# A change to a kernel

A Trainium2 kernel in raw Bass. Each change is traced through the code before it is run; then its result is given, and at the end why.

## The inputs

From the reference program:

~~~python
D_MODEL = 1024
BATCH = 1
SEQ = 256
DEPTH = 2
CHUNK = 64
N_MIXERS = 3
ALPHA = (2.0 * DEPTH) ** 0.25
BETA = (8.0 * DEPTH) ** -0.25
LN_EPS = 1e-5
RMS_EPS = 1e-6
SC_WIDTH = 3
MLA_HEADS = 8
QK_NOPE = 128
QK_ROPE = 64
V_HEAD = 128
Q_LORA = 3 * D_MODEL // 8
KV_LORA = D_MODEL // 4
ROPE_THETA = 10000.0
Q_BLOCK = 128
CONF_WIDTH = 31
D_FF = 4 * D_MODEL
N_A = len(range(0, DEPTH, N_MIXERS))
N_B = len(range(1, DEPTH, N_MIXERS))
N_C = len(range(2, DEPTH, N_MIXERS))
DEPTH_2 = 1
LEFT_CHUNKS = 8
BAND = LEFT_CHUNKS + 1
EPS = 1e-5
D_FF_2 = 2816
SSD_HEADS = 16
SSD_HEAD_DIM = 64
SSD_INNER = SSD_HEADS * SSD_HEAD_DIM
SSD_GROUPS = 2
SSD_STATE = 128
CONV_WIDTH = 4
CONV_DIM = SSD_INNER + 2 * SSD_GROUPS * SSD_STATE
ATT_HEADS = 8
ATT_HEAD_DIM = 64
ATT_INNER = ATT_HEADS * ATT_HEAD_DIM
MAX_REL = 256
MIX_WIDTH = SSD_INNER + ATT_INNER
PROJ_DIM = SSD_INNER + CONV_DIM + SSD_HEADS + 3 * ATT_INNER
_drawn_inputs = setup_inputs
def setup_inputs(seed=0):
    out = dict(first_inputs(seed))
    for name, value in second_inputs(seed + 1).items():
        if name != "x":
            out[name + "_2"] = value
    return out
def setup_inputs(seed=0):
    import zlib
    import numpy as np
    out = dict(_drawn_inputs(seed))
    spreads = {}
    factors = {'mla_g_q': 8.0,
     'mla_g_kv': 8.0,
     'ffn1_norm_2': 5.394,
     'mix_norm_2': 2.936,
     'conv_b_2': 15.315,
     'ssd_norm_2': 27.529,
     'rel_bias_2': 26.563,
     'ffn2_norm_2': 23.028,
     'final_norm_2': 22.773,
     'd_skip_2': 46.108}
    for name, (base, spread) in spreads.items():
        noise = np.random.default_rng([zlib.crc32(name.encode()), seed]).standard_normal(out[name].shape)
        drawn = base * np.exp(spread * noise) if base else spread * noise
        out[name] = __import__('jax').numpy.asarray(drawn.astype(out[name].dtype))
    for name, factor in factors.items():
        out[name] = (out[name] * factor).astype(out[name].dtype)
    return out
~~~

## The kernel

This version passes the check below. Parts that the changes do not touch are left out, as marked.

~~~python
from contextlib import ExitStack
import numpy as np
import concourse.bass as bass
from concourse import mybir
F32 = mybir.dt.float32
F32R = mybir.dt.float32r
BF16 = mybir.dt.bfloat16
ACT = mybir.ActivationFunctionType
ALU = mybir.AluOpType
AX_X = mybir.AxisListType.X
P = 128
TOKENS = 256
TILES = TOKENS // P
D = 1024
KD = D // P
HALF = 512
CHUNK_F = 256
CT = CHUNK_F // P
RING = 4
SLAB = 2048
# ... lines 21 to 45 left out
ROW_SC, ROW_XBC, ROW_XBC_B = 0, SC_TAPS * KD, SC_TAPS * KD + XBC_TAPS * XT
# ... lines 47 to 49 left out
def shape_constants():
    c = np.zeros((P, C_ALL), np.float32)
# ... lines 52 to 64 left out
def two_blocks(nc, t, consts, out):
    FF_CHUNKS = D_FF // CHUNK_F
    SG_CHUNKS = D_FF_2 // CHUNK_F
    SC_CHUNKS = D // CHUNK_F
    N_SC = 4 * SC_CHUNKS
    N_FF = 2 * FF_CHUNKS
    N_MLA = 4 + 4 + 2 + 4
    N_SG = 3 * SG_CHUNKS
# ... lines 73 to 78 stand in the diff
    S_HY = S_SG[0] + N_SG
    N_SLABS = S_SG[1] + N_SG
    width = [SLAB] * N_SLABS
    loads = [1] * N_SLABS
    for s in S_SG:
        loads[s] = loads[s + 1] = 2
    DQ, KV, UQ, UK, UV, WO = S_MLA, S_MLA + 2, S_MLA + 4, S_MLA + 8, S_MLA + 9, S_MLA + 10
# ... lines 86 to 95 left out
    VDT_K = (range(0, 3), range(3, 6), range(6, KD))
# ... lines 97 to 102 left out
    with ExitStack() as ctx:
# ... lines 104 to 107 left out
        raw = sb("raw", [P, RING, SLAB])
        weight_hi = sb("weight_hi", [P, RING, SLAB], F32R)
        weight_lo = sb("weight_lo", [P, RING, SLAB], F32R)
        x_tok = sb("x_tok", [P, TILES, D])
        normed = sb("normed", [P, TILES, D])
        x_parts = sb("x_parts", [P, KD, 2, TOKENS], F32R)
        xh, xl = x_parts[:, :, 0, :], x_parts[:, :, 1, :]
# ... lines 115 to 120 left out
        gain = sb("gain", [P, D])
        bias = sb("bias", [P, D])
        gain2 = sb("gain2", [P, D])
# ... lines 124 to 126 left out
        zeros = sb("zeros", [P, HALF], BF16)
# ... lines 128 to 137 left out
        acc = ctx.enter_context(nc.psum_tensor("acc", [P, 4, HALF], F32))
        up_banks = ctx.enter_context(nc.psum_tensor("up", [P, 4, HALF], F32))
        up = [up_banks[:, i, :] for i in range(4)]
        ident = cst[:, C_ID:C_ID + P]
        tri = cst[:, C_TRI:C_TRI + P]
        after = cst[:, C_AFTER:C_AFTER + P]
# ... lines 144 to 171 left out
        xdt = take(TILES * D, TILES, D)
        xdt_end = take(D)
# ... lines 174 to 189 left out
        first_landed, first_hi, first_lo = sem("first_landed"), sem("first_hi"), sem("first_lo")
        x_landed = [sem(f"x_landed{i}") for i in range(TILES)]
        landed = [sem(f"landed{i}") for i in range(RING)]
        hi_done, lo_done, slab_used = sem("hi_done"), sem("lo_done"), sem("slab_used")
# ... lines 194 to 203 left out
        turned, operand_high, operand_low, acc_part, seeded = (
            sem("turned"), sem("operand_high"), sem("operand_low"), sem("acc_part"), sem("seeded"))
        fresh = Sems("fresh", "sum act hidden turned hi")
        sc = Sems("sc", "c_copied ch_made conv0 y_made y_hi chunk")
        mlp = Sems("mlp", "small_out summed squared hidden_hi chunk")
        glu = Sems("glu", "small_out summed gate hidden hidden_hi chunk")
# ... lines 210 to 214 left out
        def up_view(w):
            return w.rearrange("(k p) n -> p k n", p=P)
        def up_chunks(w):
            return w.rearrange("(k p) (c f) -> p k c f", p=P, f=CHUNK_F)
        def down_chunks(w):
            return w.rearrange("(c j p) n -> p c j n", p=P, j=CT)
        def spread(v, n):
# ... lines 222 to 227 stand in the diff
            return up_banks[:, b:b + CT, TOKENS:HALF]
        def pair(a):
            return a.rearrange("p (f n) -> p f n", f=CT)
        def heads(a, n=8):
            return a.rearrange("p (h d) -> p h d", h=n)
        def per_head(a, n=8):
            return a.unsqueeze(2).to_broadcast([P, n, SSD_HD])
# ... lines 235 to 242 left out
        def _(sp):
            def load(m, dst, src):
                sp.dma_start(dst, src).then_inc(landed[m % RING], 16)
            def place_free(m):
                if m >= RING:
                    sp.wait_ge(lo_done, m - RING + 1)
            sp.dma_start(cst[:, 0:C_TRI], consts[:, 0:C_TRI]).then_inc(ident_landed, 16)
            for tile in range(TILES):
                sp.dma_start(x_tok[:, tile, :], t["x"][0, tile * P:(tile + 1) * P, :]).then_inc(x_landed[tile], 16)
# ... lines 252 to 271 stand in the diff
                first = up_view(t["ff_w1"][i])
                s = S_FF[i]
                for j in range(2):
                    place_free(s + j)
                    load(s + j, raw3(s + j, 4, HALF), first[:, 4 * j:4 * j + 4, 0:HALF])
                place_free(s + 2)
                load(s + 2, raw3(s + 2, KD, CHUNK_F), w1[:, :, 2, :])
                with sp.Fori(0, MLP_PASSES) as it:
                    for j in range(4):
                        sp.wait_ge(lo_done, 4 * it + (s + 3 + j - RING + 1))
                        chunk = 2 * it + (0, 3, 1, 4)[j]
                        slot = (s + 3 + j) % RING
                        if j % 2:
                            sp.dma_start(raw3(slot, KD, CHUNK_F), w1[:, :, bass.ds(chunk, 1), :])\
                              .then_inc(landed[slot], 16)
                        else:
                            sp.dma_start(raw3(slot, CT, D), w2[:, bass.ds(chunk, 1), :, :])\
                              .then_inc(landed[slot], 16)
                e = s + N_FF - 5
                for j, c in enumerate((4, 1, 3, 2, 1)):
                    place_free(e + j)
                    if j == 1:
                        load(e + j, raw3(e + j, KD, CHUNK_F), w1[:, :, FF_CHUNKS - c, :])
                    else:
                        load(e + j, raw3(e + j, CT, D), w2[:, FF_CHUNKS - c, :, :])
            def glu_weights(i):
# ... lines 298 to 301 left out
                for j in range(2):
                    place_free(s + j)
                    dst = raw3(s + j, 4, HALF)
                    for a, w in enumerate((wg, wu)):
                        load(s + j, dst[:, :, a * CHUNK_F:(a + 1) * CHUNK_F], w[:, 4 * j:4 * j + 4, 0, :])
                place_free(s + 2)
                load(s + 2, raw3(s + 2, KD, CHUNK_F), wg[:, :, 1, :])
                with sp.Fori(0, GLU_PASSES) as it:
                    for j in range(12):
                        sp.wait_ge(lo_done, 12 * it + (s + 3 + j - RING + 1))
                        slot = (s + 3 + j) % RING
                        c = 4 * it + j // 3
                        if j % 3 == 1:
                            sp.dma_start(raw3(slot, CT, D), wd[:, bass.ds(c, 1), :, :]).then_inc(landed[slot], 16)
                        else:
                            sp.dma_start(raw3(slot, KD, CHUNK_F), (wu, wg)[j % 3 // 2][:, :, bass.ds(c + 1 + j % 3 // 2, 1), :])\
                              .then_inc(landed[slot], 16)
                e = s + N_SG - 6
                for j, (w, c) in enumerate(((wu, 2), (wd, 3), (wg, 1), (wu, 1), (wd, 2), (wd, 1))):
                    place_free(e + j)
                    dst = raw3(e + j, CT, D) if w is wd else raw3(e + j, KD, CHUNK_F)
                    load(e + j, dst, w[:, SG_CHUNKS - c, :, :] if w is wd else w[:, :, SG_CHUNKS - c, :])
            mlp_weights(0)
            w = up_view(t["mla_w_dq"][0])
            for j in range(2):
                place_free(DQ + j)
                load(DQ + j, raw3(DQ + j, 4, Q_LORA), w[:, 4 * j:4 * j + 4, :])
            w = up_view(t["mla_w_dkv"][0])
            for j in range(2):
                place_free(KV + j)
                dst = raw3(KV + j, 4, KV_COLS)
                load(KV + j, dst[:, :, 0:KV_LORA + ROPE], w[:, 4 * j:4 * j + 4, :])
                load(KV + j, dst[:, :, KV_LORA + ROPE:], w[:, 4 * j:4 * j + 4, KV_LORA:])
            w = up_view(t["mla_w_uq"][0]).rearrange("p k (h c) -> p k h c", h=HEADS)
            for j in range(4):
                place_free(UQ + j)
                dst = raw3(UQ + j, KQ, UQ_COLS)
                for h in range(2):
                    load(UQ + j, dst[:, :, h * NOPE:(h + 1) * NOPE], w[:, :, 2 * j + h, 0:NOPE])
                    r0 = 2 * NOPE + h * ROPE
                    load(UQ + j, dst[:, :, r0:r0 + ROPE], w[:, :, 2 * j + h, NOPE:])
            for m, name in ((UK, "mla_w_uk"), (UV, "mla_w_uv")):
                place_free(m)
                load(m, raw3(m, KKV, D), t[name][0].rearrange("(k p) h d -> p k (h d)", p=P))
            w = down_chunks(t["mla_w_o"][0])
            for j in range(4):
                place_free(WO + j)
                load(WO + j, raw3(WO + j, CT, D), w[:, j, :, :])
# ... lines 350 to 352 left out
            for j, ks in enumerate(VDT_K):
                place_free(HV + j)
                dst = raw3(HV + j, len(ks), VDT)
                load(HV + j, dst[:, :, 0:ATT_INNER], w[:, ks[0]:ks[-1] + 1, V0:V0 + ATT_INNER])
                load(HV + j, dst[:, :, ATT_INNER:], w[:, ks[0]:ks[-1] + 1, DT0:DT0 + SSD_HEADS])
            for s, f0, n in ((HX, XBC0, 6), (HQK, Q0, 4), (HZ, Z0, 4)):
                for j in range(n):
                    place_free(s + j)
                    load(s + j, raw3(s + j, KD, CHUNK_F), w[:, :, f0 + j * CHUNK_F:f0 + (j + 1) * CHUNK_F])
            w = down_chunks(t["w_out_2"][0])
            for j in range(6):
                place_free(HWO + j)
                load(HWO + j, raw3(HWO + j, CT, D), w[:, (4, 5, 0, 1, 2, 3)[j], :, :])
            glu_weights(1)
            for n in range(2 * TILES):
                tile, c = n // 2, slice(n % 2 * HALF, (n % 2 + 1) * HALF)
                sp.wait_ge(norm[7]["tok"], n + 1)
                sp.dma_start(out[0, tile * P:(tile + 1) * P, c], normed[:, tile, c]).then_inc(out_landed, 16)
            sp.wait_ge(out_landed, 32 * TILES)
        @block.gpsimd
        def _(pool):
# ... lines 374 to 378 left out
            nc.gpsimd.memset(zeros[:, :], 0.0).then_inc(zeros_ready, 1)
# ... lines 380 to 427 left out
            norm_rows(5, (gain[:, :], t["mix_norm_2"][0], D))
            pool.dma_start(gain2[:, :], spread(t["ssd_norm_2"][0], D)).then_inc(hy["rows"], 16)
# ... lines 430 to 434 left out
            norm_rows(6, (gain[:, :], t["ffn2_norm_2"][0], D))
# ... lines 436 to 464 left out
            norm_rows(7, (gain[:, :], t["final_norm_2"], D))
            rms_root(7, 4.0 * RMS_EPS)
        @block.scalar
        def _(act):
# ... lines 469 to 473 left out
            def copy(dst, src, **kw):
                return nc.scalar.activation(dst, src, ACT.Copy, **kw)
            def round_slab(m):
                if m >= N_SLABS:
                    return
                act.wait_ge(landed[m % RING], landed_at[m])
                if m >= RING:
                    act.wait_ge(slab_used, m - RING + 1)
                copy(weight_hi[:, m % RING, 0:width[m]], raw[:, m % RING, 0:width[m]]).then_inc(hi_done, 1)
            def round_slab_at(m, off):
                act.wait_ge(landed[m % RING], off * (16 // RING) + landed_at[m])
                act.wait_ge(slab_used, off + (m - RING + 1))
                copy(weight_hi[:, m % RING, 0:width[m]], raw[:, m % RING, 0:width[m]]).then_inc(hi_done, 1)
            def operand_hi(b, between=()):
                for g in range(4):
                    tile, h = g // 2, g % 2
                    act.wait_ge(turned, 4 * b + g + 1)
                    copy(xh[:, 4 * h:4 * h + 4, tile * P:(tile + 1) * P],
                         up[g][:, :].rearrange("p (k n) -> p k n", k=4)).then_inc(operand_high, 1)
                    if g == 1:
                        for m in between:
                            round_slab(m)
            def seed(n, src_ready, factor):
                tile, h = n // 2, n % 2
                act.wait_ge(*src_ready)
                copy(acc[:, n, :], x_tok[:, tile, h * HALF:(h + 1) * HALF], scale=factor).then_inc(seeded, 1)
            def acc_squares(b, last, keep):
                for n in range(2 * TILES):
# ... lines 502 to 504 left out
                    else:
                        act.wait_ge(slab_used, last + 1)
                    nc.scalar.activation(normed[:, tile, h * HALF:(h + 1) * HALF], acc[:, n, :], ACT.Square,
                                         scale=float(D) ** -0.5, accum_out=mean_sq[:, tile, h:h + 1])\
                        .then_inc(norm[b]["squares"], 1)
                    if keep and h:
                        for m in (n - 1, n):
                            copy(x_tok[:, tile, (m % 2) * HALF:(m % 2 + 1) * HALF], acc[:, m, :], scale=0.5)\
                                .then_inc(norm[b]["resid"], 1)
            def mean_squares(b):
                for n in range(2 * TILES):
                    tile, h = n // 2, n % 2
                    c = slice(h * HALF, (h + 1) * HALF)
                    act.wait_ge(norm[b]["resid"], n + 1)
                    nc.scalar.activation(normed[:, tile, c], x_tok[:, tile, c], ACT.Square, scale=float(D) ** -0.5,
# ... lines 520 to 532 stand in the diff
                    if c == 1:
                        for n in range(2 * TILES):
                            seed(n, (x_landed[n // 2], 16), ALPHA)
                    if c:
                        act.wait_ge(sc["ch_made"], c)
                    copy(tmp_a[:, :], up[1][:, :]).then_inc(sc["c_copied"], 1)
                    round_slab(m + 1 + RING)
                    if c == 0:
                        act.wait_ge(cols_turned, 1)
                        copy(cols[:, :], up[3][:, 0:ROWS]).then_inc(cols_ready, 1)
                        act.wait_ge(cols_ready, 1)
                    act.wait_ge(sc["ch_made"], c + 1)
                    if c:
                        act.wait_ge(sc["y_made"], c)
                    for f in range(CT):
                        tap = cols[:, ROW_SC + (SC_TAPS - 1) * KD + CT * c + f:][:, 0:1]
# ... lines 549 to 563 stand in the diff
                        act.wait_ge(fresh["sum"], n + 1)
                    else:
                        act.wait_ge(slab_used, s + 2)
                    nc.scalar.activation((tmp_a, tmp_b)[tile][:, 0:k * P], acc[:, tile, 0:k * P], func)\
                        .then_inc(fresh["act"], 1)
                    round_slab(s + 3 + tile)
                    if tile == 0:
                        seed(2, src_ready, factor)
                        seed(3, src_ready, factor)
                for tile in range(TILES):
                    act.wait_ge(fresh["turned"], TILES * n + tile + 1)
                    copy(hh[:, 0:k, tile * P:(tile + 1) * P], up[2 + tile][:, 0:k * P].rearrange("p (f n) -> p f n", f=k))\
# ... lines 576 to 578 left out
                round_slab(s + 5)
            def mlp_part(i, b):
                s, q, before = S_FF[i], mlp, i * (FF_CHUNKS - 2)
                def small_out(par):
                    copy(pair(tmp_a[:, :]), small_part(2 * par)).then_inc(q["small_out"], 1)
                def hidden_hi(par):
                    copy(hh[:, CT * par:CT * par + CT, :], pair(tmp_c[:, :])).then_inc(q["hidden_hi"], 1)
                first_chunks(i, s, 4, ACT.Relu, (norm[b]["tok"], 2 * TILES), ALPHA)
                act.wait_ge(slab_used, s + 3)
                small_out(0)
                round_slab(s + 6)
                with act.Fori(0, MLP_PASSES) as it:
                    for j in range(4):
# ... lines 592 to 597 left out
                        else:
                            act.wait_ge(slab_used, 4 * it + (n + 1))
# ... lines 600 to 603 left out
                round_slab(n + RING)
                act.wait_ge(q["squared"], before + FF_CHUNKS - 3)
                hidden_hi(0)
                act.wait_ge(slab_used, n + 2)
                act.wait_ge(q["summed"], before + FF_CHUNKS - 3)
                small_out(1)
                round_slab(n + 1 + RING)
                act.wait_ge(slab_used, n + 3)
                act.wait_ge(q["squared"], before + FF_CHUNKS - 2)
                hidden_hi(1)
                round_slab(n + 2 + RING)
            def glu_part(i, b):
                s, q, before = S_SG[i], glu, i * (SG_CHUNKS - 1)
                def small_out(dst, b):
                    copy(pair(dst[:, :]), small_part(b)).then_inc(q["small_out"], 1)
                def gate():
                    nc.scalar.activation(tmp_c[:, :], tmp_a[:, :], ACT.Silu).then_inc(q["gate"], 1)
                def hidden_hi(par):
                    copy(hh[:, CT * par:CT * par + CT, :], pair(tmp_d[:, :])).then_inc(q["hidden_hi"], 1)
                first_chunks(2 + i, s, CT, ACT.Silu, (norm[b]["resid"], 2 * TILES), 2.0)
                act.wait_ge(slab_used, s + 3)
                small_out(tmp_a, 0)
                round_slab(s + 6)
                act.wait_ge(q["summed"], 2 * before + 1)
                gate()
                def chunk(off, c, j, rounded):
                    n = s + 3 + j
                    act.wait_ge(slab_used, off + (n + 1))
                    small_out(tmp_b, 2)
                    rounded(n + RING)
                    act.wait_ge(q["hidden"], c + (before + 1))
                    hidden_hi((c_par(j) + 1) % 2)
                    rounded(n + 1 + RING)
                def next_gate(off, c, j, rounded):
                    n = s + 3 + j
                    act.wait_ge(slab_used, off + (n + 3))
# ... lines 640 to 645 left out
                with act.Fori(0, GLU_PASSES) as it:
                    for j in range(0, 12, 3):
                        rounded = lambda m: round_slab_at(m, 12 * it)
                        chunk(12 * it, 4 * it + j // 3, j, rounded)
                        next_gate(12 * it, 4 * it + j // 3, j, rounded)
                c, j = SG_CHUNKS - 3, 12 * GLU_PASSES
                chunk(0, c, j, round_slab)
                next_gate(0, c, j, round_slab)
                n = s + N_SG - 3
                act.wait_ge(slab_used, n + 1)
                small_out(tmp_b, 2)
                round_slab(n + RING)
                act.wait_ge(q["hidden"], before + SG_CHUNKS - 1)
# ... lines 659 to 662 left out
            act.wait_ge(slab_used, DQ + 2)
# ... lines 664 to 680 left out
            act.wait_ge(slab_used, KV + 2)
            copy(pe_raw[:, 0, :], up[0][:, 0:TOKENS]).then_inc(mla["pe"], 1)
# ... lines 683 to 685 left out
            for j in range(4):
                act.wait_ge(slab_used, UQ + j + 1)
                if j:
                    act.wait_ge(mla["rotated"], j)
                copy(pe_raw[:, (j + 1) % 2, :], up[2 + j % 2][:, 0:TOKENS]).then_inc(mla["pe"], 1)
# ... lines 691 to 694 left out
            for j in range(4):
                if j < 3:
                    act.wait_ge(mla["k_ps"], j + 1)
                else:
                    act.wait_ge(slab_used, UK + 1)
# ... lines 700 to 703 left out
            act.wait_ge(slab_used, UV + 1)
            copy(v_a[:, 0, :].rearrange("p (h n) -> p h n", h=2), acc[:, 0:2, :]).then_inc(mla["v0"], 1)
            def attention(i, scale, prob, s_tile, t_bank, o_hi, o_tiles, lag):
                q = att[i]
                def step(h):
# ... lines 709 to 719 left out
                    if 1 <= h <= HEADS:
# ... lines 721 to 724 left out
                        copy(prob_t[:, g % 2, :], t_bank[:, 0:384]).then_inc(q["t_out"], 1)
                    if h >= lag:
# ... lines 727 to 729 left out
                        copy(o_hi(dst), src).then_inc(q["o_hi"], 1)
# ... lines 731 to 748 left out
            for tile in range(TILES):
                act.wait_ge(slab_used, HV + 3)
                copy(v_b[:, tile, 0:VDT // 2], acc[:, 2 * tile, 0:VDT // 2]).then_inc(hy["v_out"], 1)
# ... lines 752 to 763 left out
            for j in range(6):
                act.wait_ge(slab_used, HX + j + 1)
# ... lines 766 to 778 left out
            def keys_queries(j):
                act.wait_ge(slab_used, HQK + j + 1)
# ... lines 781 to 788 left out
            for g in range(4):
                act.wait_ge(hy["xs_ps"], g + 1)
                copy(y_tok[:, g // 2, g % 2 * HALF:(g % 2 + 1) * HALF], acc[:, g, :]).then_inc(hy["xs_out"], 1)
            keys_queries(1)
            for g in range(SSD_GROUPS):
                act.wait_ge(hy["cb_ps"], g + 1)
                copy(cb_off[:, g, :], up[g][:, P:2 * P]).then_inc(hy["cb_act"], 1)
# ... lines 796 to 799 left out
            for p in range(4):
# ... lines 801 to 810 left out
                act.wait_ge(slab_used, HZ + p + 1)
# ... lines 812 to 819 left out
            round_slab(HZ + 3 + RING)
            for tile in range(TILES):
                act.wait_ge(hy["y_gated"], 1 + tile)
                nc.scalar.activation(z_gate[tile][:, :], y_tok[:, tile, :], ACT.Square, scale=float(D) ** -0.5,
                                     accum_out=sumsq[:, 2 + tile:3 + tile]).then_inc(hy["sumsq"], 1)
            round_slab(HWO + RING)
            for g in range(4):
                act.wait_ge(hy["y_ps_t"], g + 1)
                copy(xh[:, 4 * (g % 2):4 * (g % 2) + 4, (g // 2) * P:(g // 2 + 1) * P],
                     up[g][:, :].rearrange("p (k n) -> p k n", k=4)).then_inc(hy["y_hi"], 1)
            for j in (1, 2, 3):
                round_slab(HWO + j + RING)
# ... lines 832 to 836 left out
        def _(dve):
# ... lines 838 to 843 left out
            def rest(dst, whole, high):
                return vec.tensor_tensor(dst, whole, high.bitcast(F32), ALU.subtract)
            def split_slab(m):
                if m >= N_SLABS:
                    return
                dve.wait_ge(hi_done, m + 1)
                w = width[m]
                rest(weight_lo[:, m % RING, 0:w], raw[:, m % RING, 0:w], weight_hi[:, m % RING, 0:w])\
                    .then_inc(lo_done, 1)
            def split_slab_at(m, off):
                dve.wait_ge(hi_done, off + (m + 1))
                w = width[m]
                rest(weight_lo[:, m % RING, 0:w], raw[:, m % RING, 0:w], weight_hi[:, m % RING, 0:w])\
                    .then_inc(lo_done, 1)
            def halves(a):
                return a.rearrange("p (h n) -> p h n", h=2)
            def operand_lo(b, tiles=range(TILES)):
                for tile in tiles:
                    for h in range(2):
                        g = 2 * tile + h
                        dve.wait_ge(operand_high, 4 * b + g + 1)
                        rest(xl[:, 4 * h:4 * h + 4, tile * P:(tile + 1) * P],
                             up[g][:, :].rearrange("p (k n) -> p k n", k=4),
                             xh[:, 4 * h:4 * h + 4, tile * P:(tile + 1) * P]).then_inc(operand_low, 1)
            def product_done(b, tile, h, last):
# ... lines 869 to 872 left out
                else:
                    dve.wait_ge(slab_used, last + 1)
            HALVES = (slice(0, HALF), slice(HALF, D))
# ... lines 876 to 903 left out
            def rms_norm(b, row, roots_before, rows_landed, tiles=range(TILES), of_acc=False):
                for tile in tiles:
                    dve.wait_ge(norm[b]["rstd"], roots_before + tile + 1)
                    dve.wait_ge(norm[b]["rows"], rows_landed)
                    if b == 5:
                        dve.wait_ge(norm[b]["resid"], 2 * tile + 2)
                    for h, c in enumerate(HALVES):
                        src = acc[:, 2 * tile + h, :] if of_acc else x_tok[:, tile, c]
                        vec.scalar_tensor_tensor(normed[:, tile, c], src, rstd[:, 2 + tile:3 + tile],
# ... lines 913 to 921 stand in the diff
            for c in range(SC_CHUNKS):
                split_slab(m + RING)
                split_slab(m + 1 + RING)
                dve.wait_ge(slab_used, m + 3)
                dve.wait_ge(sc["c_copied"], c + 1)
                vec.tensor_tensor(tmp_b[:, :], up[2][:, :], tmp_a[:, :], ALU.mult).then_inc(sc["ch_made"], 1)
                if c == 0:
                    dve.wait_ge(cols_ready, 1)
                dve.wait_ge(sc["conv0"], CT * (c + 1))
                for back in (1, 2):
                    for f in range(CT):
                        o = f * TOKENS
                        row = ROW_SC + (SC_TAPS - 1 - back) * KD + CT * c + f
                        ins = vec.scalar_tensor_tensor(
                            tmp_c[:, o + back:o + TOKENS], tmp_b[:, o:o + TOKENS - back], cols[:, row:row + 1],
                            tmp_c[:, o + back:o + TOKENS], ALU.mult, ALU.add)
# ... lines 938 to 952 stand in the diff
                return rest(hl[:, CT * par:CT * par + CT, :], pair(whole[:, :]), hh[:, CT * par:CT * par + CT, :])
            def first_chunks(n, s, k, both, ready):
                split_slab(s + 2)
                for tile in range(TILES):
                    dve.wait_ge(fresh["act"], TILES * n + tile + 1)
                    a = (tmp_a, tmp_b)[tile][:, 0:k * P]
                    b = acc[:, tile, k * P:2 * k * P] if both else a
                    vec.tensor_tensor((tmp_c, tmp_d)[tile][:, 0:k * P], a, b, ALU.mult).then_inc(fresh["hidden"], 1)
                    split_slab(s + 3 + tile)
                for tile in range(TILES):
                    dve.wait_ge(fresh["hi"], TILES * n + tile + 1)
                    rest(hl[:, 0:k, tile * P:(tile + 1) * P], up[2 + tile][:, 0:k * P].rearrange("p (f n) -> p f n", f=k),
                         hh[:, 0:k, tile * P:(tile + 1) * P]).then_inc(ready, 1)
                split_slab(s + 5)
            def mlp_part(i):
# ... lines 968 to 974 left out
                first_chunks(i, s, 4, False, q["chunk"])
# ... lines 976 to 978 left out
                with dve.Fori(0, MLP_PASSES) as it:
                    for j in range(4):
                        n = s + 3 + j
                        par = j // 2
                        if j % 2 == 0:
                            dve.wait_ge(q["hidden_hi"], 2 * it + (before + 1 + par))
                            hidden_lo(par, tmp_c).then_inc(q["chunk"], 1)
# ... lines 986 to 991 left out
                hidden_lo(0, tmp_c).then_inc(q["chunk"], 1)
# ... lines 993 to 997 left out
                hidden_lo(1, tmp_c).then_inc(q["chunk"], 1)
                split_slab(n + 2 + RING)
            def glu_part(i):
# ... lines 1001 to 1004 left out
                def gated(c):
                    dve.wait_ge(q["gate"], c)
                    dve.wait_ge(q["summed"], 2 * c)
                    vec.tensor_tensor(tmp_d[:, :], tmp_b[:, :], tmp_c[:, :], ALU.mult).then_inc(q["hidden"], 1)
                first_chunks(2 + i, s, CT, True, q["chunk"])
                summed(2 * before + 1, 0, tmp_a)
                split_slab(s + 6)
                def chunk(c, j, split):
# ... lines 1013 to 1018 left out
                    hidden_lo(par, tmp_d).then_inc(q["chunk"], 1)
# ... lines 1020 to 1024 left out
                with dve.Fori(0, GLU_PASSES) as it:
                    for j in range(0, 12, 3):
                        split = lambda m: split_slab_at(m, 12 * it)
                        chunk(4 * it + j // 3, j, split)
                        next_gate(4 * it + j // 3, j, split)
                c, j = SG_CHUNKS - 3, 12 * GLU_PASSES
                chunk(c, j, split_slab)
                next_gate(c, j, split_slab)
                chunk(c + 1, j + 3, split_slab)
# ... lines 1034 to 1057 left out
            for g, (k, n) in enumerate(((0, 2), (2, 1), (3, 2))):
                dve.wait_ge(mla["t_hi"], g + 1)
                rest(xl[:, k:k + n, :], up[1 + g][:, 0:n * TOKENS].rearrange("p (k n) -> p k n", k=n),
                     xh[:, k:k + n, :]).then_inc(mla["t_lo"], 1)
# ... lines 1062 to 1070 left out
            dve.wait_ge(slab_used, UV + 1)
# ... lines 1072 to 1084 left out
            def attention(i, scale, prob, s_bank, row_max, o_part, o_lo, o_hi, lag, late=False):
                q = att[i]
                def step(h, between=None):
# ... lines 1088 to 1101 left out
                    for g in range(max(h - lag - (late and h == HEADS), 0), h - lag + (not late or h != HEADS - 1)):
                        dve.wait_ge(q["o_hi"], g + 1)
                        dst, src = o_part(g)
                        rest(o_lo(dst), src, o_hi(dst)).then_inc(q["o_lo"], 1)
# ... lines 1106 to 1126 left out
            dve.wait_ge(slab_used, HV + 3)
# ... lines 1128 to 1252 left out
            for g in range(4):
                tile, f = g // 2, g % 2
                dve.wait_ge(hy["y_hi"], g + 1)
                rest(xl[:, 4 * f:4 * f + 4, tile * P:(tile + 1) * P], up[g][:, :].rearrange("p (k n) -> p k n", k=4),
                     xh[:, 4 * f:4 * f + 4, tile * P:(tile + 1) * P]).then_inc(hy["y_lo"], 1)
# ... lines 1258 to 1265 left out
        def _(pe):
            mm = nc.tensor.matmul
            def weights(m, off=0):
                pe.wait_ge(lo_done, off + (m + 1))
            def up_block(dst, m, col, step, k_tiles, x_tile=0, w_tile=0, first=True, last=True):
                for k in range(k_tiles):
                    c = (w_tile + k) * step + col
                    w_h = weight_hi[:, m % RING, c:c + P]
                    w_l = weight_lo[:, m % RING, c:c + P]
                    mm(dst, w_h, xh[:, x_tile + k, :], start=first and k == 0, stop=False)
# ... lines 1276 to 1301 stand in the diff
                    if f and between:
                        between()
                    bank = up[b + f]
                    w_h, w_l = [[w[:, m % RING, k * CHUNK_F + f * P:k * CHUNK_F + f * P + P] for k in range(KD)]
                                for w in (weight_hi, weight_lo)]
                    for k in range(KD):
                        mm(bank.rearrange("p (a n) -> p a n", a=2), w_h[k], x_parts[:, k, :, :], start=k == 0,
                           stop=k == KD - 1, skip_group_check=True)
                    for k in range(KD):
                        ins = mm(bank[:, 0:TOKENS], w_l[k], xh[:, k, :], start=False, stop=k == KD - 1,
                                 skip_group_check=True)
                ins.then_inc(slab_used, 1)
            def token_block(dst, s_h, s_l, w_h, w_l, first, last):
                open_group = dict(skip_group_check=True)
                for d, h, l in zip(dst, w_h, w_l):
                    mm(d, s_h, h, start=first, stop=False, **open_group)
                    mm(d, s_h, l, start=False, stop=False, **open_group)
                for d, h in zip(dst, w_h):
                    ins = mm(d, s_l, h, start=False, stop=last, **open_group)
                return ins
            def down_block(m, s_h, s_l, j, tile, halves, first, last):
                cut = slice(tile * P, (tile + 1) * P)
                c = [slice(j * D + h * HALF, j * D + (h + 1) * HALF) for h in halves]
                return token_block([acc[:, 2 * tile + h, :] for h in halves], s_h(j)[:, cut], s_l(j)[:, cut],
                                   [weight_hi[:, m % RING, x] for x in c], [weight_lo[:, m % RING, x] for x in c],
                                   first, last)
            def down_product(m, s_h, s_l, k_tiles, between=None):
                for j in range(k_tiles):
                    if j and between:
                        between()
                    for tile in range(TILES):
                        ins = down_block(m, s_h, s_l, j, tile, (0, 1), False, False)
                ins.then_inc(slab_used, 1)
            def last_products(b, k_tiles, slabs):
                for tile, halves in ((0, (0, 1)), (1, (0,)), (1, (1,))):
                    for n, (m, s_h, s_l, ready) in enumerate(slabs):
                        if tile == 0:
                            weights(m)
# ... lines 1340 to 1342 left out
                        if tile and halves == (1,):
                            ins.then_inc(slab_used, 1)
                    if halves != (1,):
                        ins.then_inc(acc_part, 1)
            def hidden(par, j0=0):
                return (lambda j: hh[:, CT * par + j0 + j, :]), (lambda j: hl[:, CT * par + j0 + j, :])
            def keep_warm(n):
                for _ in range(n):
                    mm(up[3][:, :], zeros[:, 0:P], zeros[:, :], start=True, stop=True)
            def turn_tile(b, src, tile):
                if b == 0:
                    pe.wait_ge(x_landed[tile], 16)
                for h in range(2):
                    if b:
                        pe.wait_ge(norm[b]["tok"], 2 * tile + h + 1)
                    for j in range(4):
                        f = (4 * h + j) * P
# ... lines 1360 to 1395 stand in the diff
            def fresh_product(b, m, k_tiles, dst, n, tile, middle=lambda: None):
                open_group = dict(skip_group_check=True)
                cut = slice(tile * P, (tile + 1) * P)
                def pieces(j, f):
                    at = (f - k_tiles[j][0]) * n * len(dst)
                    return [(d, slice(at + i * n, at + (i + 1) * n)) for i, d in enumerate(dst)]
                for j, ks in enumerate(k_tiles):
                    weights(m + j)
                    for f in ks:
                        if f % 4 == 0:
                            pe.wait_ge(operand_high, 4 * b + 2 * tile + f // 4 + 1)
                        for d, c in pieces(j, f):
                            mm(d, xh[:, f, cut], weight_hi[:, (m + j) % RING, c], start=f == 0, stop=False, **open_group)
                            mm(d, xh[:, f, cut], weight_lo[:, (m + j) % RING, c], start=False, stop=False, **open_group)
                middle()
                for j, ks in enumerate(k_tiles):
                    for f in ks:
                        if f % 4 == 0:
                            pe.wait_ge(operand_low, 4 * b + 2 * tile + f // 4 + 1)
                        for d, c in pieces(j, f):
                            ins = mm(d, xl[:, f, cut], weight_hi[:, (m + j) % RING, c], start=False, stop=f == KD - 1,
                                     **open_group)
                    if tile:
                        ins.then_inc(slab_used, 1)
                return ins
            BY_FOUR = (range(0, 4), range(4, KD))
            def first_chunks(n, b, src, s, k, ready):
# ... lines 1423 to 1426 left out
                def turn_hidden():
                    for tile in range(TILES):
                        pe.wait_ge(fresh["hidden"], TILES * n + tile + 1)
# ... lines 1430 to 1433 left out
                weights(s + 2)
# ... lines 1435 to 1438 left out
            def mlp_part(i, b, src):
                s, q, before = S_FF[i], mlp, i * FF_CHUNKS
                first_chunks(i, b - 1, src, s, 4, (q["chunk"], before + 2))
                with pe.Fori(0, MLP_PASSES) as it:
                    for j in range(4):
                        m = s + 3 + j
                        weights(m, 4 * it)
                        if j % 2:
                            wide_product(m, (2, 0)[j // 2])
                        else:
                            pe.wait_ge(q["chunk"], 2 * it + (before + 1 + j // 2))
                            down_product(m, *hidden(j // 2), CT)
                m = s + N_FF - 5
                weights(m)
                pe.wait_ge(q["chunk"], before + FF_CHUNKS - 3)
                down_product(m, *hidden(0), CT)
                weights(m + 1)
                wide_product(m + 1, 2)
                weights(m + 2)
                pe.wait_ge(q["chunk"], before + FF_CHUNKS - 2)
                down_product(m + 2, *hidden(1), CT)
                last_products(b, CT, [(m + 3, *hidden(0), lambda: pe.wait_ge(q["chunk"], before + FF_CHUNKS - 1)),
                                      (m + 4, *hidden(1), lambda: pe.wait_ge(q["chunk"], before + FF_CHUNKS))])
            def glu_part(i, b, src):
                s, q, before, sums = S_SG[i], glu, i * (SG_CHUNKS + 1), 2 * i * (SG_CHUNKS - 1)
                first_chunks(2 + i, b - 1, src, s, CT, (q["chunk"], before + 2))
                def up_and_down(off, c, m, par):
                    weights(m, off)
                    pe.wait_ge(q["chunk"], c + (before + 2))
                    wide_product(m, 2)
                    weights(m + 1, off)
                    down_product(m + 1, *hidden(par), CT)
                def next_gate(off, c, m):
                    weights(m + 2, off)
# ... lines 1473 to 1482 left out
                weights(m)
                pe.wait_ge(q["chunk"], before + SG_CHUNKS - 2 + 2)
                wide_product(m, 2)
                last_products(b, CT, [(m + 1, *hidden(1), lambda: None),
                                      (m + 2, *hidden(0), lambda: pe.wait_ge(q["chunk"], before + SG_CHUNKS + 1))])
# ... lines 1488 to 1509 left out
            for j in range(2):
                up_block(up[0][:, 0:TOKENS], KV + j, KV_LORA, KV_COLS, 4, 4 * j, 0, j == 0, j == 1)\
                    .then_inc(slab_used, 1)
            def partner(r):
# ... lines 1514 to 1516 left out
                mm(acc[:, 3, 0:TOKENS], swap, pe_raw[:, r % 2, :], start=True, stop=True).then_inc(mla["swapped"], 1)
# ... lines 1518 to 1526 left out
            for j in range(4):
# ... lines 1528 to 1532 left out
                up_block(up[2 + j % 2][:, 0:TOKENS], UQ + j, 2 * NOPE, UQ_COLS, KQ).then_inc(slab_used, 1)
# ... lines 1534 to 1537 left out
            for j in range(4):
                for f in range(2):
                    ins = up_block(up[j][:, f * TOKENS:(f + 1) * TOKENS], UK, (2 * j + f) * NOPE, D, KKV, KQ)
                ins.then_inc(mla["k_ps"] if j < 3 else slab_used, 1)
# ... lines 1542 to 1553 left out
            ins.then_inc(slab_used, 1)
# ... lines 1555 to 1627 left out
            for j in range(6):
# ... lines 1629 to 1632 left out
                if j == 3:
# ... lines 1634 to 1638 left out
                    mm(acc[:, 2, 64:64 + SSD_HEADS], tri, adt_tile(0), start=True, stop=True).then_inc(hy["cum_ps"], 1)
# ... lines 1640 to 1689 left out
            for p in range(4):
# ... lines 1691 to 1702 left out
                token_product(HZ + p, lambda t: acc[:, 1, t * TOKENS:(t + 1) * TOKENS], CHUNK_F, CHUNK_F, KD, 0,
                              True, True).then_inc(slab_used, 1)
# ... lines 1705 to 1728 left out
            ins.then_inc(slab_used, 1)
# ... lines 1730 to 1756 left out
~~~

## The check

Each version is built for the chip and then run in the instruction-level simulator with its race detector on. The run must end, and the outputs must be finite and agree with the reference within bounds. A version can fail by a data race, a semaphore race, a deadlock, NaN or inf, wrong values, a read of memory that it has not written, or a refusal by the build. The simulator fills memory that was never written with NaN and refuses most reads of bytes that still belong to an earlier tile.

## Change 1, to the kernel above

~~~diff
--- before.py
+++ after.py
@@ -73,6 +73,7 @@
     MLP_PASSES, GLU_PASSES = (FF_CHUNKS - 4) // 2, (SG_CHUNKS - 3) // 4
     N_HY = 2 + 1 + 6 + 4 + 4 + 6
     S_SC = 0
+    DOWN = [S_SC + n for n in (9, 13, 14, 15)]
     S_FF = [S_SC + N_SC, S_SC + N_SC + N_FF + N_MLA]
     S_MLA = S_FF[0] + N_FF
     S_SG = [S_FF[1] + N_FF, S_FF[1] + N_FF + N_SG + N_HY]
@@ -222,6 +223,8 @@
             return v.rearrange("(a n) -> a n", a=1).to_broadcast([P, n])
         def raw3(m, a, b):
             return raw[:, m % RING, 0:a * b].rearrange("p (a b) -> p a b", a=a)
+        def columns(a, f):
+            return a[:, 0, :].rearrange("p (k n) -> p k n", k=KD)[:, :, f * P:(f + 1) * P]
         def main_part(b):
             return up_banks[:, b:b + CT, 0:TOKENS]
         def small_part(b):
@@ -252,20 +255,19 @@
             w_in = up_view(t["sc_w_in"][0])
             w_out = down_chunks(t["sc_w_out"][0])
             m = S_SC
-            for c in range(SC_CHUNKS + 1):
+            for c in range(SC_CHUNKS + 2):
                 for part in range(3 if c < SC_CHUNKS else 0):
                     place_free(m)
                     f0 = part * D + c * CHUNK_F
-                    k0 = 0
+                    n0 = 0
                     if m == 0:
-                        k0 = KD // 2
-                        sp.dma_start(raw3(m, KD, CHUNK_F)[:, 0:k0, :], w_in[:, 0:k0, f0:f0 + CHUNK_F])\
-                            .then_inc(first_landed, 16)
-                    load(m, raw3(m, KD, CHUNK_F)[:, k0:, :], w_in[:, k0:, f0:f0 + CHUNK_F])
+                        n0 = P
+                        sp.dma_start(raw3(m, KD, CHUNK_F)[:, :, 0:n0], w_in[:, :, f0:f0 + n0]).then_inc(first_landed, 16)
+                    load(m, raw3(m, KD, CHUNK_F)[:, :, n0:], w_in[:, :, f0 + n0:f0 + CHUNK_F])
                     m += 1
-                if c:
+                if c >= 2:
                     place_free(m)
-                    load(m, raw3(m, CT, D), w_out[:, c - 1, :, :])
+                    load(m, raw3(m, CT, D), w_out[:, c - 2, :, :])
                     m += 1
             def mlp_weights(i):
                 w1, w2 = up_chunks(t["ff_w1"][i]), down_chunks(t["ff_w2"][i])
@@ -520,13 +522,13 @@
                                          accum_out=mean_sq[:, tile, h:h + 1]).then_inc(norm[b]["squares"], 1)
             operand_hi(0)
             act.wait_ge(first_landed, 16)
-            copy(weight_hi[:, 0, 0:SLAB // 2], raw[:, 0, 0:SLAB // 2]).then_inc(first_hi, 1)
+            copy(columns(weight_hi, 0), columns(raw, 0)).then_inc(first_hi, 1)
             act.wait_ge(landed[0], landed_at[0])
-            copy(weight_hi[:, 0, SLAB // 2:], raw[:, 0, SLAB // 2:]).then_inc(hi_done, 1)
+            copy(columns(weight_hi, 1), columns(raw, 1)).then_inc(hi_done, 1)
             for m in range(1, RING):
                 round_slab(m)
             m = S_SC
-            for c in range(SC_CHUNKS + 1):
+            for c in range(SC_CHUNKS):
                 if c < SC_CHUNKS:
                     round_slab(m + RING)
                     act.wait_ge(slab_used, m + 2)
@@ -549,15 +551,19 @@
                         nc.scalar.activation(tmp_c[:, f * TOKENS:(f + 1) * TOKENS],
                                              tmp_b[:, f * TOKENS:(f + 1) * TOKENS], ACT.Copy, scale=tap)\
                             .then_inc(sc["conv0"], 1)
+                    if c >= 2:
+                        round_slab(m + 2 + RING)
+                        act.wait_ge(slab_used, DOWN[c - 2] + 1)
                     act.wait_ge(sc["y_made"], c + 1)
                     copy(hh[:, CT * (c % 2):CT * (c % 2) + CT, :],
                          tmp_d[:, :].rearrange("p (f n) -> p f n", f=CT)).then_inc(sc["y_hi"], 1)
-                    round_slab(m + 2 + RING)
+                    if c < 2:
+                        round_slab(m + 2 + RING)
                     m += 3
-                if 0 < c < SC_CHUNKS:
-                    if c < SC_CHUNKS - 1:
-                        round_slab(m + RING)
+                if c == 2:
+                    round_slab(m + RING)
                     m += 1
+            round_slab(m + RING)
             def first_chunks(n, s, k, func, src_ready, factor):
                 for tile in range(TILES):
                     if tile == 0:
@@ -913,9 +919,9 @@
                                                  row[:, c], ALU.mult, ALU.mult).then_inc(norm[b]["tok"], 1)
             operand_lo(0)
             dve.wait_ge(first_hi, 1)
-            rest(weight_lo[:, 0, 0:SLAB // 2], raw[:, 0, 0:SLAB // 2], weight_hi[:, 0, 0:SLAB // 2]).then_inc(first_lo, 1)
+            rest(columns(weight_lo, 0), columns(raw, 0), columns(weight_hi, 0)).then_inc(first_lo, 1)
             dve.wait_ge(hi_done, 1)
-            rest(weight_lo[:, 0, SLAB // 2:], raw[:, 0, SLAB // 2:], weight_hi[:, 0, SLAB // 2:]).then_inc(lo_done, 1)
+            rest(columns(weight_lo, 1), columns(raw, 1), columns(weight_hi, 1)).then_inc(lo_done, 1)
             for m in range(1, RING):
                 split_slab(m)
             m = S_SC
@@ -938,15 +944,18 @@
                     then(ins)
                 b_bank = up[3 if c % 2 else 0]
                 vec.tensor_tensor(tmp_d[:, :], b_bank[:, :], tmp_c[:, :], ALU.mult).then_inc(sc["y_made"], 1)
+                if c >= 2:
+                    split_slab(m + 2 + RING)
                 dve.wait_ge(sc["y_hi"], c + 1)
                 rest(hl[:, CT * (c % 2):CT * (c % 2) + CT, :], tmp_d[:, :].rearrange("p (f n) -> p f n", f=CT),
                      hh[:, CT * (c % 2):CT * (c % 2) + CT, :]).then_inc(sc["chunk"], 1)
-                split_slab(m + 2 + RING)
+                if c < 2:
+                    split_slab(m + 2 + RING)
                 m += 3
-                if c:
-                    if c < SC_CHUNKS - 1:
-                        split_slab(m + RING)
+                if c == 2:
+                    split_slab(m + RING)
                     m += 1
+            split_slab(m + RING)
             layer_norm(1, S_SC + N_SC - 1, 32, "tok")
             operand_lo(1)
             def hidden_lo(par, whole):
@@ -1276,26 +1285,33 @@
                     mm(dst, w_h, xl[:, x_tile + k, :], start=False, stop=False)
                     ins = mm(dst, w_l, xh[:, x_tile + k, :], start=False, stop=last and k == k_tiles - 1)
                 return ins
-            def up_product(m, bank, b=None):
+            def up_product(m, bank):
+                for f in range(CT):
+                    ins = up_block(bank[:, f * TOKENS:(f + 1) * TOKENS], m, f * P, CHUNK_F, KD)
+                ins.then_inc(slab_used, 1)
+            def first_product(m, bank):
                 for f in range(CT):
                     dst = bank[:, f * TOKENS:(f + 1) * TOKENS]
-                    if b is None:
-                        ins = up_block(dst, m, f * P, CHUNK_F, KD)
-                        continue
                     w_h, w_l = [[w[:, m % RING, k * CHUNK_F + f * P:k * CHUNK_F + f * P + P] for k in range(KD)]
                                 for w in (weight_hi, weight_lo)]
+                    if m == 0 and f == 0:
+                        pe.wait_ge(operand_high, 4)
+                        pe.wait_ge(operand_low, 1)
+                        pe.wait_ge(first_hi, 1)
+                    else:
+                        pe.wait_ge(hi_done, m + 1)
                     for k in range(KD):
-                        if (f, k) == (0, 0):
-                            pe.wait_ge(operand_low, 4 * b + 1)
-                        if f == 0 and k in (0, KD // 2):
-                            pe.wait_ge(operand_high, 4 * b + 3 + k // 4)
-                            if b == 0:
-                                pe.wait_ge(*((lo_done, 1) if k else (first_lo, 1)))
                         mm(dst, w_h[k], xh[:, k, :], start=k == 0, stop=False)
-                        mm(dst, w_l[k], xh[:, k, :], start=False, stop=False)
-                    pe.wait_ge(operand_low, 4 * b + 4)
+                    if m == 0 and f == 0:
+                        pe.wait_ge(operand_low, 4)
                     for k in range(KD):
-                        ins = mm(dst, w_h[k], xl[:, k, :], start=False, stop=k == KD - 1)
+                        mm(dst, w_h[k], xl[:, k, :], start=False, stop=False)
+                    if m == 0 and f == 0:
+                        pe.wait_ge(first_lo, 1)
+                    else:
+                        weights(m)
+                    for k in range(KD):
+                        ins = mm(dst, w_l[k], xh[:, k, :], start=False, stop=k == KD - 1)
                 ins.then_inc(slab_used, 1)
             def wide_product(m, b, between=None):
                 for f in range(CT):
@@ -1360,36 +1376,38 @@
                         ins = nc.tensor.transpose(up[2 * tile + h][:, j * P:(j + 1) * P], src[:, tile, f:f + P], ident)
                     ins.then_inc(turned, 1)
             pe.wait_ge(zeros_ready, 4)
-            keep_warm(8)
+            for n in range(8):
+                mm(acc[:, n % 4, :], zeros[:, 0:P], zeros[:, :], start=True, stop=True)
             pe.wait_ge(ident_landed, 16)
             for tile in range(TILES):
                 turn_tile(0, x_tok, tile)
             m = S_SC
             for c in range(SC_CHUNKS):
                 if c == 1:
-                    for n in range(10):
-                        mm(acc[:, n % 4, :], zeros[:, 0:P], zeros[:, :], start=True, stop=True)
                     pe.wait_ge(cols_ready, 1)
-                if c:
-                    weights(m)
-                up_product(m, up[3 if c % 2 else 0], 0 if c == 0 else None)
-                weights(m + 1)
-                if c:
-                    pe.wait_ge(sc["c_copied"], c)
-                up_product(m + 1, up[1])
                 if c == 0:
+                    first_product(m, up[0])
+                    first_product(m + 1, up[1])
                     pe.wait_ge(const_landed, 64)
                     nc.tensor.transpose(up[3][:, 0:ROWS], rows[:, :], ident[0:ROWS, 0:ROWS]).then_inc(cols_turned, 1)
-                weights(m + 2)
-                if c:
+                    first_product(m + 2, up[2])
+                else:
+                    weights(m)
+                    if c >= 2:
+                        pe.wait_ge(sc["y_made"], c - 1)
+                    up_product(m, up[3 if c % 2 else 0])
+                    weights(m + 1)
+                    pe.wait_ge(sc["c_copied"], c)
+                    up_product(m + 1, up[1])
+                    weights(m + 2)
                     pe.wait_ge(sc["ch_made"], c)
-                up_product(m + 2, up[2])
+                    up_product(m + 2, up[2])
                 m += 3
-                if 0 < c < SC_CHUNKS - 1:
+                if c >= 2:
                     weights(m)
-                    pe.wait_ge(sc["chunk"], c)
+                    pe.wait_ge(sc["chunk"], c - 1)
                     pe.wait_ge(seeded, 4)
-                    down_product(m, *hidden((c - 1) % 2), CT)
+                    down_product(m, *hidden(c % 2), CT)
                     m += 1
             last_products(1, CT, [(m + j, *hidden(j), lambda c=SC_CHUNKS - 1 + j: pe.wait_ge(sc["chunk"], c))
                                   for j in range(2)])
~~~

### Trace

1. Hunks in order.
- Hunk 1: `DOWN` = 9, 13, 14, 15.
- Hunk 2: `columns(a, f)`, an 8x128 strided view of slot 0.
- Hunk 3, sync queue: slab 0 is split by columns rather than by k. `w_out` slabs move one chunk later. Touches `raw`, `first_landed`, `landed`.
- Hunks 4 and 5, ScalarE: slot-0 roundings by columns, new rounding order, new wait on `slab_used` before `hh`.
- Hunks 6 and 7, VectorE: the same for `weight_lo`, with a new split order.
- Hunk 8, TensorE: `up_product` loses `b`; new `first_product`.
- Hunk 9, TensorE: warm-up moves to `acc`, the ten later zero matmuls go, a `y_made` wait appears, down products come one chunk later.

2. Slab numbering, `SC_CHUNKS` = 4.
- Loader: c=0 loads 0,1,2; c=1 loads 3,4,5; c=2 loads 6,7,8 and then 9 with `w_out[:, 0]`; c=3 loads 10,11,12 and then 13 with `w_out[:, 1]`; c=4 and c=5 load 14 and 15 with chunks 2 and 3.
- TensorE: 0..2, 3..5, 6..8, down 9, 10..12, down 13. m is then 14, and `last_products` takes 14 and 15.
- Both lists agree with `DOWN` and with `N_SC` = 16.

3. Does slab 0 arrive complete? `[:, :, 0:n0]` with n0=128 goes to `first_landed`; `[:, :, n0:]` from `f0 + n0` goes to `landed[0]`, one load as before. Later slabs have n0=0 and load whole. ScalarE waits `first_landed, 16` before `columns(raw, 0)` and `landed[0]` before `columns(raw, 1)`. Each view covers k*256+f*128 onward for 128 elements, which is what `first_product` slices. Each DMA has its own semaphore and waits for the full 16, as the Trainium skill's DMA page demands. The views are three-dimensional, stepping partitions in dim 0, in SBUF: legal.

4. ScalarE and VectorE slab order. ScalarE:
- c=0 rounds 4,5,6; c=1 rounds 7,8,9.
- c=2 (m=6) rounds 10, 11, 12; then m=9 rounds 13 and m becomes 10.
- c=3 rounds 14, 15, 16; m=13; the line after the loop rounds 17.

VectorE splits 4,5,6 / 7,8,9 / 10,11,12,13 / 14,15,16 / 17. The orders match, so `hi_done` and `lo_done` counts name the right slabs. The old loops also ended at 17 (c=3 did 15,16,17), so later counts keep their base.

5. Can `hh`/`hl` be overwritten too soon? Chunk 0 sits in half 0 and is read by down 9 with `hidden(c % 2)` at c=2, that is `hidden(0)`, after `chunk` >= 1. Chunk 2 writes half 0 after `act.wait_ge(slab_used, DOWN[c - 2] + 1)`, which is 10: slabs 0..9 used. Chunk 1 is read by down 13 from half 1, and chunk 3 waits for 14. `hl` is written after `y_hi` 3 or 4, which follows that wait. `last_products` waits `chunk` 3 for `hidden(0)` and 4 for `hidden(1)`. Closed.

6. Does the new wait make a cycle? ScalarE at c=2 needs `slab_used` 10.
- Down 9 needs `lo_done` 10: VectorE split 9 at the end of c=1, and ScalarE rounded 9 in c=1 with `slab_used` 6. It also needs `chunk` 1 and `seeded` 4, both made by c=1.
- Slab 8 before it needs `ch_made` 2, made in c=1.
- VectorE at c=2 splits 12 before waiting `y_hi` 3. ScalarE rounds 12 after `conv0`, needing only `slab_used` 9, and before the wait for 10.

At c=3: round 14 needs `slab_used` 11. TensorE slab 10 needs `lo_done` 11 and `y_made` 2; slab 11 needs `lo_done` 12 and `c_copied` 3; slab 12 needs `lo_done` 13 and `ch_made` 3. All were made in c=2. Down 13 needs `lo_done` 14: round 13 after `slab_used` 10, split 13 at the end of VectorE's c=2. It also needs `chunk` 2. Hence `slab_used` reaches 14 without chunk 3, so ScalarE's wait and round 17 (also 14) end. Round 16 needs 13 and raw slot 0, freed by `lo_done` 13. No cycle.

7. Bytes behind the first product. Transposes fill `up[0..3]`; ScalarE and VectorE read them. `first_product(0, up[0])` waits `operand_high` 4 and `operand_low` 1, so both readers of `up[0]` are done, and all of `xh` exists. `first_hi` covers the f=0 columns. `operand_low` 4 precedes `xl`; `first_lo` precedes `w_l`. For f=1, `hi_done` 1 and `weights(0)` cover the rest. For m=1,2: `hi_done` m+1, then `lo_done` m+1. Banks `up[1]`, `up[2]`, `up[3]` are free since `operand_low` 4 was passed earlier on the queue. Starting f=1 clears the `has_written` bits of the bank, but f=0 is finished and only bits are cleared, so its data stays.

8. `up[3]` and `cols`. The transpose of `rows` comes after `const_landed` 64, into a free bank; ScalarE copies it to `cols` and raises `cols_ready`. TensorE at c=1 waits `cols_ready` before slab 3 goes to `up[3]`. TensorE issues slab 2 after the transpose, while ScalarE waits only `slab_used` 2 and then `cols_turned`; no circular need.

9. Bank reuse at c>=2. VectorE reads `up[0]` for chunk 0 at `y_made` 1 and `up[3]` for chunk 1 at `y_made` 2. Formerly the down product's `chunk` wait covered this; it has moved. The new `pe.wait_ge(sc["y_made"], c - 1)` gives 1 at c=2 and 2 at c=3, before the write. `up[1]` waits `c_copied` c and `up[2]` waits `ch_made` c. Closed.

10. Removed zero matmuls on `acc`: does the seeded accumulation still see set bits? The Trainium skill's PSUM page says ScalarE writes do not touch the bits, and a matmul without `first_mm` adds only where they are set. The eight warm-up matmuls run `n % 4` over all of `acc`, 128 partitions by 512 columns, after `zeros_ready` 4. Nothing printed writes `acc` from TensorE before down 9; transposes and products go to `up`, other banks. ScalarE seeds after `slab_used` 5, hence after the warm-up on the in-order matmul queue, which the TensorE page gives as in-order completion. The bits are set and the seeds survive. Down 9 waits `seeded` 4.

11. `tmp_d`, read by ScalarE and by the VectorE rest of chunk c, is rewritten by VectorE at chunk c+1: chunk c's `y_hi` wait covers ScalarE's read, and chunk c+1's `conv0` wait, which follows `ch_made`, covers VectorE's own. The moved split sits between `y_made` and that rest and touches only weight slots. `tmp_a`, `tmp_b`, `tmp_c` waits are untouched.

12. `up_product` no longer takes `b`. Printed calls pass two arguments; calls in left-out lines, if any, are not visible. Lines 1340 to 1342 of `last_products` are also unseen, with unchanged arguments.

13. Weighing: no printed line yields a fault. The riskiest access is the `hh` half rewritten at c=2 while down 9 may be reading it, closed by `slab_used` 10; next is the seeded `acc`, closed by the early warm-up over all four banks. The forecast is a pass, with small doubt for the unseen callers.

Verdict before the run: it passes the check (chance of passing: 88 in 100).

### Result

The version passed the check. It also gave the right result on a Trainium2 chip.

## Why change 1 passed

A near version failed with a data race:

~~~text
PsumBankConflict: PSUM bank conflict (core 0): PE WRITE(up) and the earlier DVE READ(up) both use PSUM bank 4, partitions 0-31, and nothing orders them: the earlier instruction is DVE instruction #1 and engine PE is only synchronized with DVE instructions through #0.
Prior Instruction I-1954 : DVE TensorTensor wait:S[operand_high]>=1 out=[dt.float32r@x_parts_set+256:[[4096, 128], [512, 4], [1, 128]]] in=[dt.float32@up_set:[[2048, 128], [1, 512]], dt.float32@x_parts_set:[[4096, 128], [512, 4], [1, 128]]] op=AluOpType.subtract  update:S[operand_low]++1
[cut]
~~~

From that version to this one:

~~~diff
--- before.py
+++ after.py
@@ -1297,4 +1297,5 @@
                     if m == 0 and f == 0:
                         pe.wait_ge(operand_high, 4)
+                        pe.wait_ge(operand_low, 1)
                         pe.wait_ge(first_hi, 1)
                     else:
~~~

The easiest place to break is the first write of `first_product(m, up[0])`. Before it, `up[0]` holds the transposed operand, which ScalarE copies to `xh` and VectorE then reads again in `operand_lo(0)` to form `xl`. `pe.wait_ge(operand_high, 4)` covers only the ScalarE copies. `pe.wait_ge(operand_low, 1)` covers the VectorE read of `up[0]`, because `operand_lo` takes g=0 first.

The near version lacks exactly that line. Its message names a PE write to `up` against DVE instruction #1, a `TensorTensor` subtract that waits `operand_high>=1`, reads 512 columns of `up` and raises `operand_low`: the g=0 `rest`. PE was synchronized with DVE only through #0. `first_hi` does not help, since ScalarE raises it and does not wait on `operand_low`. The later `pe.wait_ge(operand_low, 4)` stands after the eight `w_h`·`xh` products that already write the bank.

The rule comes from the message, and the PSUM page agrees: two engines on one bank and quadrant must be ordered. The old code kept it with `pe.wait_ge(operand_low, 4 * b + 1)` at `(f, k) == (0, 0)`.

The second risk, seeds added in `acc`, is held by the warm-up matmuls over all four `acc` banks, which set the bits before the seeds arrive.

The trace in hindsight. The forecast was right. Step 7 decided it: "waits `operand_high` 4 and `operand_low` 1, so both readers of `up[0]` are done" is the pair the near version's message shows unordered. Step 7 also rightly puts `operand_low` 4 before the writes to `up[1]` and `up[2]`.

Recounted and holding: the slab order and `DOWN` (steps 2, 4), the waits for 10 and 14 on `slab_used` (steps 5, 6), the `y_made` counts 1 and 2 (step 9), and the `acc` bits (step 10). Step 6 has one slip: of the waits at c=3 it says "All were made in c=2", but `y_made` 2 is already made in VectorE's c=1; that is earlier, so the conclusion of no cycle stands.

Step 12 rested on left-out lines: other callers of `up_product` and lines inside `last_products`. The pass settles both doubts for the simulator, and the chip run gave the right result as well.

To carry over. When a first matmul is reordered so that it needs only the high half of an operand, check that it still waits for every engine that reads the PSUM bank it overwrites, including the one computing the low half from that bank.
